# A change to a kernel

A Trainium2 kernel in Tile. Each change is traced through the code before it is run; then its result is given, and at the end why.

## The inputs

From the reference program:

~~~python
D_MODEL = 2048
BATCH = 1
SEQ = 512
DEPTH = 1
ATTN_HEAD_DIM = 64
D_ATTN = D_MODEL // 2
N_ATTN_HEADS = D_ATTN // ATTN_HEAD_DIM
ROT_DIM = ATTN_HEAD_DIM // 4
ROPE_THETA = 500000.0
DILATED_PATTERNS = ((128, 1), (512, 4), (2048, 16))
ATTN_BLOCK = 128
SSM_HEAD_DIM = 64
D_SSM = D_MODEL // 2
N_SSM_HEADS = D_SSM // SSM_HEAD_DIM
SSM_GROUPS = 4
SSM_STATE = 128
CONV_WIDTH = 4
SSD_CHUNK = 128
D_CONV = D_SSM + 2 * SSM_GROUPS * SSM_STATE
DT_MIN = 1e-3
DT_MAX = 1e-1
D_MIX = D_ATTN + D_SSM
D_IN = 3 * D_ATTN + D_SSM + D_CONV + N_SSM_HEADS
N_MEM = 256
N_CROSS_HEADS = 4
CROSS_HEAD_DIM = 128
D_CROSS = N_CROSS_HEADS * CROSS_HEAD_DIM
D_FF = 4 * D_MODEL
EPS = 1e-6
kernel_name = "hymba_ssd_dilated_attn_memxattn_sqrelu"
_drawn_inputs = setup_inputs
def setup_inputs(seed: int = 0) -> dict:
    key = jax.random.key(seed)
    ks = jax.random.split(key, 26)
    f32 = jnp.float32
    def nrm(k, shape, scale):
        return jax.random.normal(k, shape, f32) * scale
    def gain(k, shape):
        return 1.0 + 0.02 * jax.random.normal(k, shape, f32)
    dt0 = jnp.exp(jax.random.uniform(ks[9], (DEPTH, N_SSM_HEADS), f32, math.log(DT_MIN), math.log(DT_MAX)))
    return {
        "x": nrm(ks[0], (BATCH, SEQ, D_MODEL), 1.0),
        "mem": nrm(ks[1], (BATCH, N_MEM, D_MODEL), 1.0),
        "positions": jnp.broadcast_to(jnp.arange(SEQ, dtype=jnp.int32), (BATCH, SEQ)),
        "g_mix": gain(ks[2], (DEPTH, D_MODEL)),
        "w_in": nrm(ks[3], (DEPTH, D_MODEL, D_IN), D_MODEL ** -0.5),
        "g_q": gain(ks[4], (DEPTH, ATTN_HEAD_DIM)),
        "g_k": gain(ks[5], (DEPTH, ATTN_HEAD_DIM)),
        "g_attn_out": gain(ks[6], (DEPTH, D_ATTN)),
        "conv_w": nrm(ks[7], (DEPTH, CONV_WIDTH, D_CONV), CONV_WIDTH ** -0.5),
        "conv_b": nrm(ks[8], (DEPTH, D_CONV), 0.02),
        "dt_bias": dt0 + jnp.log(-jnp.expm1(-dt0)),
        "a_log": jnp.log(jax.random.uniform(ks[10], (DEPTH, N_SSM_HEADS), f32, 1.0, 16.0)),
        "d_skip": 1.0 + 0.1 * jax.random.normal(ks[11], (DEPTH, N_SSM_HEADS), f32),
        "g_ssm_out": gain(ks[12], (DEPTH, D_SSM)),
        "w_out": nrm(ks[13], (DEPTH, D_MIX, D_MODEL), D_MIX ** -0.5),
        "g_cross": gain(ks[14], (DEPTH, D_MODEL)),
        "g_mem": gain(ks[15], (DEPTH, D_MODEL)),
        "w_cq": nrm(ks[16], (DEPTH, D_MODEL, D_CROSS), D_MODEL ** -0.5),
        "w_ckv": nrm(ks[17], (DEPTH, D_MODEL, 2 * D_CROSS), D_MODEL ** -0.5),
        "g_cq": gain(ks[18], (DEPTH, CROSS_HEAD_DIM)),
        "g_ck": gain(ks[19], (DEPTH, CROSS_HEAD_DIM)),
        "w_co": nrm(ks[20], (DEPTH, D_CROSS, D_MODEL), D_CROSS ** -0.5),
        "g_mlp": gain(ks[21], (DEPTH, D_MODEL)),
        "w_up": nrm(ks[22], (DEPTH, D_MODEL, D_FF), D_MODEL ** -0.5),
        "w_down": nrm(ks[23], (DEPTH, D_FF, D_MODEL), D_FF ** -0.5),
    }
def setup_inputs(seed=0):
    import zlib
    import numpy as np
    out = dict(_drawn_inputs(seed))
    spreads = {}
    factors = {'g_q': 5.86,
     'g_k': 5.041,
     'g_attn_out': 5.111,
     'conv_b': 3.896,
     'g_ssm_out': 5.409,
     'g_cross': 8.0,
     'g_mem': 8.0,
     'g_cq': 8.0,
     'g_ck': 8.0,
     'g_mlp': 10.027}
    for name, (base, spread) in spreads.items():
        noise = np.random.default_rng([zlib.crc32(name.encode()), seed]).standard_normal(out[name].shape)
        drawn = base * np.exp(spread * noise) if base else spread * noise
        out[name] = jnp.asarray(drawn.astype(out[name].dtype))
    for name, factor in factors.items():
        out[name] = (out[name] * factor).astype(out[name].dtype)
    return out
~~~

## The kernel

This version passes the check below. Parts that the changes do not touch are left out, as marked.

~~~python
from contextlib import ExitStack
import numpy as np
import concourse.bass as bass
import concourse.tile as tile
from concourse import mybir
from concourse._compat import with_exitstack
F32 = mybir.dt.float32
F32R = mybir.dt.float32r
I32 = mybir.dt.int32
AF = mybir.ActivationFunctionType
OP = mybir.AluOpType
AX = mybir.AxisListType
S = 512
D = 2048
NT = 4
NK = 16
NH = 16
FF = 8192
FCH = 1024
EPS = 1e-6
MAGIC = 12582912.0
TWO_PI = 2.0 * np.pi
C_COL, C_ID, C_TRI, C_FREQ, C_SEL, C_ROW, C_MASK = 0, 192, 320, 448, 456, 472, 640
# ... lines 24 to 26 left out
def pack_vectors(inputs):
# ... lines 28 to 38 left out
    for name in ("g_q", "g_k", "dt_bias", "a_log"):
        n = inputs[name].shape[1]
        c[:, o:o + n] = inputs[name]
        o += n
    c[:, C_ID:C_ID + 128] = np.eye(128, dtype=np.float32)
    for col, dblk in enumerate((3, 2, 1, 0)):
        dist = dblk * 128 + i[:, None] - i[None, :]
        n = (((dist >= 0) & (dist <= 128)).astype(np.float64)
             + ((dist >= 0) & (dist % 4 == 0)) + ((dist >= 0) & (dist % 16 == 0)))
        c[:, C_MASK + col * 128:C_MASK + (col + 1) * 128] = np.where(n > 0, -np.log(np.maximum(n, 1)), 1e30)
    c[:, C_TRI:C_TRI + 128] = i[:, None] <= i[None, :]
    c[:, C_FREQ:C_FREQ + 8] = (500000.0 ** (-2.0 * np.arange(8) / 16.0)).astype(np.float32)
    c[:32, C_SEL:C_SEL + 16] = np.concatenate([np.eye(16), np.eye(16)])
    return c
def pack_rows(w, n):
    k, m = w.shape
    return np.ascontiguousarray(w.reshape(k // 256, 2, 128, m // n, n).transpose(3, 0, 2, 1, 4))
# ... lines 56 to 61 stand in the diff
    return {
        "vec": pack_vectors(inputs),
        "x": np.ascontiguousarray(inputs["x"][0]),
        "xT": np.ascontiguousarray(inputs["x"][0].T),
        "memT": np.ascontiguousarray(inputs["mem"][0].T.reshape(8, 2, 128, 256).transpose(0, 2, 1, 3)),
        "pos": np.ascontiguousarray(inputs["positions"][0].reshape(4, 128).T),
        "wqk": pack_rows(w[:, :2048], 512),
        "wv0": pack_rows(v[:, :320], 320),
        "wv1": pack_rows(v[:, 320:640], 320),
        "wv2": pack_rows(v[:, 640:], 400),
        "wzx": pack_cols(w[:, 3072:6144]),
        "wout": pack_rows(inputs["w_out"][0], 512),
# ... lines 74 to 95 stand in the diff
        return pp.tile([128, 512], F32, name=tag, tag=tag, bufs=MMB if tag == "mm" else 8 - MMB)
    def h3(ap, a):
        return ap.rearrange("p (a b) -> p a b", a=a)
    act.preload_act_table_set("natural_log_exp_and_others")
    cst = cp.tile([128, C_COLS], F32, name="cst")
    nc.sync.dma_start(cst[:, :C_ID], vec[:, :C_ID])
    ident = cst[:, C_ID:C_ID + 128]
    nmask = cst[:, C_MASK:C_MASK + 512]
# ... lines 104 to 109 stand in the diff
    for name, n in COL_VECTORS + (("w0", 16), ("w1", 16), ("w2", 16), ("w3", 16), ("d_skip", 8)):
        cols[name] = cst[:, o:o + n]
        o += n
    c_mix, c_cross, c_mem, c_mlp = (cols[n] for n in ("g_mix", "g_cross", "g_mem", "g_mlp"))
    c_attn, c_ssm, c_ck, c_cb, dsk = (cols[n] for n in ("g_attn_out", "g_ssm_out", "g_ck", "conv_b", "d_skip"))
# ... lines 115 to 117 left out
    def rsqrt(dst, ssq, n):
        w = ssq.shape[1]
        v, y, t = small(w, "v"), small(w, "y"), small(w, "t")
        dve.tensor_scalar(v, ssq, 1.0 / n, EPS, op0=OP.mult, op1=OP.add)
        act.activation(y, v, AF.Ln)
        act.activation(y, y, AF.Exp, scale=-0.5)
        dve.tensor_tensor(t, y, y, OP.mult)
        dve.scalar_tensor_tensor(t, t, -0.5, v, op0=OP.mult, op1=OP.mult)
        dve.scalar_tensor_tensor(dst, t, 1.5, y, op0=OP.add, op1=OP.mult)
# ... lines 127 to 130 left out
        act.activation(y, y, AF.Exp, scale=-0.5)
# ... lines 132 to 135 left out
    def split(src, w=512):
        hi, lo = big(F32R), big(F32R)
        act.activation(hi[:, :w], src, AF.Copy)
        dve.tensor_tensor(lo[:, :w], src, hi[:, :w].bitcast(F32), OP.subtract)
        return hi, lo
    def split_scaled(ps, col, w=512):
        hi, lo = big(F32R), big(F32R)
        act.activation(hi[:, :w], ps, AF.Copy, scale=col)
        dve.scalar_tensor_tensor(lo[:, :w], ps, col, hi[:, :w].bitcast(F32), op0=OP.mult, op1=OP.subtract)
        return hi, lo
    def load(src):
        a, n = src.shape[1], src.shape[2]
        raw = wp.tile([128, 1024], F32, name="wr", tag="wr", bufs=WR)[:, :a * n]
# ... lines 149 to 159 stand in the diff
        pe.matmul(ps, l[0], r[1], start=False, stop=False)
        pe.matmul(ps, l[1], r[0], start=False, stop=stop)
    def gemm_rows(acts, w, nt=NT, ahead=(), hooks=None):
        n, nk = w.shape[3], 2 * w.shape[0]
        ps = [bank("mm") for _ in range(nt)]
# ... lines 165 to 171 stand in the diff
                for t in range(nt):
                    ts = slice(t * 128, t * 128 + 128)
                    mm3(ps[t][:, :n], (acts[k + kk][0][:, ts], acts[k + kk][1][:, ts]),
                        (wh[:, kk, :], wl[:, kk, :]), k + kk == 0, k + kk == nk - 1)
        return ps
    def gemm_cols(acts, w):
        ps = bank("mm")
        nk = len(acts)
        for k in range(0, nk, 8):
            wh, wl = weights(w[k // 8])
            for kk in range(8):
                mm3(ps, (wh[:, kk, :], wl[:, kk, :]), acts[k + kk], k + kk == 0, k + kk == nk - 1)
        return ps
    def transposes(dst, srcs):
        for i, src in enumerate(srcs):
            pe.transpose(dst[:, i * 128:i * 128 + src.shape[0]], src, ident)
    def token_sums(sq, nt):
        p, s = bank(), small(nt, "ts")
        for t in range(nt):
# ... lines 191 to 212 stand in the diff
            act.activation(xt_raw[d], xt_raw[d], AF.Square)
            if d:
                dve.tensor_tensor(xt_raw[0], xt_raw[0], xt_raw[d], OP.add)
        for step in rope_steps[i]:
            step()
        if i == 6:
            act.activation(aneg, aneg, AF.Exp)
# ... lines 220 to 230 stand in the diff
    cqs = cp.tile([128, 1], F32, name="cqs")
    freq = cst[:, C_FREQ:C_FREQ + 8]
    ang, red, jk, sn, cs, zz = (small(32, n) for n in ("ang", "red", "jk", "sn", "cs", "zz"))
    def ts(out_, in_, a, b=None, op0=OP.mult, op1=OP.add):
        if b is None:
            return lambda: dve.tensor_scalar(out_, in_, a, None, op0=op0)
        return lambda: dve.tensor_scalar(out_, in_, a, b, op0=op0, op1=op1)
    def stt(out_, in0, sc, in1, op0=OP.mult, op1=OP.add):
        return lambda: dve.scalar_tensor_tensor(out_, in0, sc, in1, op0=op0, op1=op1)
    def tt(out_, in0, in1, op=OP.mult):
        return lambda: dve.tensor_tensor(out_, in0, in1, op)
    def cpy(out_, in_):
        return lambda: dve.tensor_copy(out_, in_)
    r_ = [ts(cqs, cols["g_cq"], 128.0 ** -0.5), ts(gq_b, gq_b, -(64.0 ** -0.5)), cpy(pos_f, pos_i),
# ... lines 245 to 253 left out
    p1 = 6.28125
    p2 = float(np.round((TWO_PI - p1) * 2.0 ** 21) / 2.0 ** 21)
    p3 = float(TWO_PI - p1 - p2)
    r_ += [stt(ang, jk, -pc, ang) for pc in (p1, p2, p3)]
    r_ += [ts(ang, ang, 0.25), tt(zz, ang, ang), ts(sn, zz, 1.0 / 362880.0)]
    r_ += [stt(sn, sn, cf, zz, OP.add, OP.mult) for cf in (-1.0 / 5040.0, 1.0 / 120.0, -1.0 / 6.0)]
    r_ += [stt(sn, sn, 1.0, ang, OP.add, OP.mult), ts(cs, zz, -1.0 / 3628800.0)]
    r_ += [stt(cs, cs, cf, zz, OP.add, OP.mult) for cf in (1.0 / 40320.0, -1.0 / 720.0, 1.0 / 24.0, -0.5)]
    r_ += [ts(cs, cs, 1.0, op0=OP.add)]
    for _ in range(2):
        r_ += [tt(zz, sn, sn), stt(sn, sn, 2.0, cs, OP.mult, OP.mult), ts(cs, zz, -2.0, 1.0)]
    r_ += [cpy(rope_c[:, :, i, :], h3(cs, 4)) for i in range(2)]
    r_ += [ts(rope_s[:, :, 0, :], h3(sn, 4), -1.0), cpy(rope_s[:, :, 1, :], h3(sn, 4))]
    n_ = -(-len(r_) // 6)
# ... lines 268 to 287 stand in the diff
            dve.tensor_tensor(q3, q3, g_b[:, None, :].to_broadcast([128, 8, 64]), OP.mult)
            q4 = q3[:, :, 0:16].rearrange("p h (a b) -> p h a b", a=2)
            ta, tb = small(128, "ta"), small(128, "tb")
            ta4 = ta.rearrange("p (h a b) -> p h a b", h=8, a=2)
            tb4 = tb.rearrange("p (h a b) -> p h a b", h=8, a=2)
            dve.tensor_tensor(ta4, q4, rope_c[:, t, None, :, :].to_broadcast([128, 8, 2, 8]), OP.mult)
            for i in range(2):
                dve.tensor_tensor(tb4[:, :, i, :], q4[:, :, 1 - i, :],
                                  rope_s[:, t, None, i, :].to_broadcast([128, 8, 8]), OP.mult)
            dve.tensor_tensor(q4, ta4, tb4, OP.add)
        for j in range(4):
            p = bank()
            transposes(p, [qn[t][:, j * 128:j * 128 + 128] for t in range(NT)])
            o = big()
# ... lines 302 to 310 left out
    for h0, nh, w in ((0, 5, wv0), (5, 5, wv1), (10, 6, wv2)):
        ps = gemm_rows(hT, w[0])
# ... lines 313 to 321 left out
    u, s1, z1, p1t = small(64, "u"), small(64, "s1"), small(64, "z1"), small(64, "p1")
    act.activation(u, dtrf, AF.Abs)
    act.activation(u, u, AF.Exp, scale=-1.0)
# ... lines 325 to 329 left out
    for kk in (17, 15, 13, 11, 9, 7, 5, 3):
        dve.scalar_tensor_tensor(p1t, p1t, 1.0 / kk, z1, op0=OP.add, op1=OP.mult)
    dve.scalar_tensor_tensor(p1t, p1t, 1.0, s1, op0=OP.add, op1=OP.mult)
# ... lines 333 to 359 left out
    O = []
    def attention(j):
        PT = {}
        for a in range(2):
            hs = slice(64 * a, 64 * a + 64)
            nmx, den = small(4, "nmx"), small(4, "den")
            P = []
            for t in range(NT):
# ... lines 368 to 374 left out
                act.activation(b[:, :n], b[:, :n], AF.Exp, scale=-1.0, bias=nmx[:, t:t + 1],
                               accum_out=den[:, t:t + 1])
            rd = small(4, "rd")
# ... lines 378 to 403 left out
        act.activation(e, src, AF.Exp, scale=-1.0)
        act.activation(e, e, AF.Ln, bias=onec)
        act.activation(e, e, AF.Exp, scale=-1.0)
        return e
    def conv(ps, ci):
        b, r_ = big(), big()
        dve.tensor_tensor(r_, ps, rb, OP.mult)
        act.activation(b, r_, AF.Identity, bias=c_cb[:, ci:ci + 1], scale=c_cw[3][:, ci:ci + 1])
        for s in range(1, 4):
            dve.scalar_tensor_tensor(b[:, s:], r_[:, :512 - s], c_cw[3 - s][:, ci:ci + 1], b[:, s:],
                                     op0=OP.mult, op1=OP.add)
# ... lines 415 to 417 left out
    BT, CT, BS, CB = {}, {}, {}, {}
    for j in range(8):
        attention(j)
        g = j // 2
        if j % 2 == 0:
# ... lines 423 to 428 stand in the diff
        BS[g] = big()
        act.activation(BS[g][:, :384], p[:, :384], AF.Copy)
        p = bank()
        for c in range(4):
            cs_ = slice(c * 128, c * 128 + 128)
            pe.matmul(p[:, cs_], BT[g][:, cs_], CT[g][:, cs_], start=True, stop=True)
        CB[g] = big()
        dve.tensor_tensor(h3(CB[g], 4), h3(p, 4), tri[:, None, :].to_broadcast([128, 4, 128]), OP.mult)
    def norm_cols(tiles, cols_, n):
        acc = None
        for b in tiles:
            q = big()
            act.activation(q, b, AF.Square)
            if acc is None:
                acc = q
            else:
                dve.tensor_tensor(acc, acc, q, OP.add)
        p = bank()
        pe.matmul(p, ones, acc, start=True, stop=True)
        r = rsqrt_bank(p, n)
# ... lines 449 to 454 stand in the diff
        zt = big()
        dve.tensor_tensor(zt, zp, rb, OP.mult)
        e = silu_gate(zt)
# ... lines 458 to 464 stand in the diff
        dve.tensor_tensor(v4(xdd[:, :384], 3), v4(p[:, :384], 3),
                          ddt[:, 0:3, 2 * j:2 * j + 2, None].to_broadcast([128, 3, 2, 64]), OP.mult)
        st = bank()
# ... lines 468 to 474 stand in the diff
                o = c * 128 + a * 64
                dve.scalar_tensor_tensor(H[:, o:o + 64], H[:, o - 128:o - 64], cdec[:, c, 2 * j + a:2 * j + a + 1],
                                         st[:, o:o + 64], op0=OP.mult, op1=OP.add)
        Wt, Ce = [], []
        for a in range(2):
# ... lines 480 to 489 stand in the diff
                    act.activation(w[:, cs_], bc[:, cs_], AF.Relu, bias=acs[:, c, h:h + 1], scale=-1.0)
                else:
                    dve.tensor_scalar(w[:, cs_], bc[:, cs_], acs[:, c, h:h + 1], 0.0, op0=OP.subtract, op1=OP.min)
            act.activation(w, w, AF.Exp, scale=-1.0 if a == 0 else 1.0)
            dve.tensor_tensor(w, w, CB[g], OP.mult)
            Wt.append(w)
            Ce.append(ce)
        y = bank()
        for c in range(4):
            cs_ = slice(c * 128, c * 128 + 128)
            for a in range(2):
                o = c * 128 + a * 64
                pe.matmul(y[64 * a:64 * a + 64, cs_], xd[:, o:o + 64], Wt[a][:, cs_], start=True, stop=c == 0)
            for a in range(2):
                o = c * 128 + a * 64
                if c:
                    pe.matmul(y[64 * a:64 * a + 64, cs_], H[:, o - 128:o - 64], Ce[a][:, cs_], start=False, stop=True)
        dve.scalar_tensor_tensor(xt, xt, dsk[:, j:j + 1], y, op0=OP.mult, op1=OP.add)
        dve.tensor_tensor(xt, xt, zt, OP.mult)
        return xt
    Y = []
    prev = None
    for j in range(9):
        if j < 8:
            xt = conv(gemm_cols(hT, wzx[8 + j]), j)
            zp = gemm_cols(hT, wzx[j])
        if prev:
            Y.append(ssd(j - 1, *prev))
            if j % 2 == 0:
# ... lines 519 to 632 stand in the diff
            transposes(p, [P[h, t][:, m * 128:m * 128 + 128] for t in range(NT)])
            b = big()
            if m:
                act.activation(b, p, AF.Copy)
# ... lines 637 to 679 stand in the diff
    import concourse.bacc as _bacc
    from concourse.bass_utils import run_bass_kernel_spmd as _run
    nc = _bacc.Bacc("TRN2", target_bir_lowering=False, num_devices=1)
    arrays, args = {}, []
    packed = pack({k: np.asarray(v) for k, v in inputs.items()})
    for name in _ARRAYS:
        a = packed[name]
        arrays[f"in_{name}_dram"] = a
        args.append(nc.dram_tensor(f"in_{name}_dram", a.shape, mybir.dt.from_np(a.dtype), kind="ExternalInput").ap())
    args.append(nc.dram_tensor("out_0_dram", (1, S, D), F32, kind="ExternalOutput").ap())
# ... lines 690 to 693 left out
~~~

## The check

Each version is built for the chip and then run in the instruction-level simulator with its race detector on. The run must end, and the outputs must be finite and agree with the reference within bounds. A version can fail by a data race, a semaphore race, a deadlock, NaN or inf, wrong values, a read of memory that it has not written, or a refusal by the build. The simulator fills memory that was never written with NaN and refuses most reads of bytes that still belong to an earlier tile. Tile gives a tile its slot at its first write; tiles of one tag take their slots in the order in which the code first writes them, while other ready work may be reordered; a deadlock over slots is found when the kernel is built.

## Change 1, to the kernel above

~~~diff
--- before.py
+++ after.py
@@ -56,6 +56,10 @@
 def pack_cols(w):
     k, m = w.shape
     return np.ascontiguousarray(w.reshape(k // 1024, 8, 128, m // 128, 128).transpose(3, 0, 2, 1, 4))
+def pack_up(w):
+    k, m = w.shape
+    t = w.reshape(k // 512, 2, 2, 128, m // 256, 2, 128).transpose(4, 0, 3, 5, 2, 1, 6)
+    return np.ascontiguousarray(np.stack([t[:, :, :, 1, 0], t[:, :, :, 0, 0], t[:, :, :, 0, 1], t[:, :, :, 1, 1]], axis=3))
 def pack(inputs):
     w = inputs["w_in"][0]
     v = np.concatenate([w[:, 2048:3072], w[:, 6144:6160]], axis=1)
@@ -74,22 +78,27 @@
         "wcq": pack_rows(inputs["w_cq"][0], 512),
         "wckv": pack_rows(inputs["w_ckv"][0], 512),
         "wco": pack_rows(inputs["w_co"][0], 512),
-        "wup": pack_cols(inputs["w_up"][0]),
+        "wup": pack_up(inputs["w_up"][0]),
         "wdown": pack_rows(inputs["w_down"][0], 512),
     }
 @with_exitstack
 def tile_layer(ctx, tc, vec, x, xT, memT_d, pos, wqk, wv0, wv1, wv2, wzx, wout, wcq, wckv, wco, wup, wdown,
-               out):
+               out, dump=None):
     nc = tc.nc
     act, dve, pe = nc.scalar, nc.vector, nc.tensor
     out = out[0]
     cp = ctx.enter_context(tc.tile_pool(name="cp", bufs=1))
     wp = ctx.enter_context(tc.tile_pool(name="wp", bufs=2))
-    bp = ctx.enter_context(tc.tile_pool(name="bp", bufs=NBUF))
+    dp = ctx.enter_context(tc.tile_pool(name="dp", bufs=1, space=bass.MemoryType.DRAM))
     sp = ctx.enter_context(tc.tile_pool(name="sp", bufs=4))
     pp = ctx.enter_context(tc.tile_pool(name="pp", bufs=8, space=bass.MemoryType.PSUM))
+    bp = ctx.enter_context(tc.tile_pool(name="bp", bufs=NBUF))
+    mixer = ExitStack()
+    bq = mixer.enter_context(tc.tile_pool(name="bq", bufs=NBUFQ))
     def big(dtype=F32):
         return bp.tile([128, 512], dtype, name="b", tag="b")
+    def scratch():
+        return bq.tile([128, 512], F32, name="q", tag="q")
     def small(w, name="s"):
         return sp.tile([128, w], F32, name=name, tag=f"s{w}", bufs=4 if w > 32 else 12)
     def bank(tag="aux"):
@@ -104,6 +113,8 @@
     tri = cst[:, C_TRI:C_TRI + 128]
     ones = cp.tile([128, 128], F32, name="ones")
     nc.gpsimd.memset(ones, 1.0)
+    for _ in range(WARM):
+        pe.matmul(bank()[:, :128], ones, ones, start=True, stop=True)
     onec = cp.tile([128, 1], F32, name="onec")
     nc.gpsimd.memset(onec, 1.0)
     cols, o = {}, C_COL
@@ -149,11 +160,12 @@
         nc.sync.dma_start(h3(raw, a), src)
         return raw, a, a * n
     def weights(src):
-        raw, a, n = src if isinstance(src, tuple) else load(src)
-        hi = wp.tile([128, 1024], F32R, name="wh", tag="wh", bufs=WH)[:, :n]
-        lo = wp.tile([128, 1024], F32R, name="wl", tag="wl", bufs=WH)[:, :n]
-        act.activation(hi, raw, AF.Copy)
-        dve.tensor_tensor(lo, raw, hi.bitcast(F32), OP.subtract)
+        with tc.high_priority(PRI):
+            raw, a, n = src if isinstance(src, tuple) else load(src)
+            hi = wp.tile([128, 1024], F32R, name="wh", tag="wh", bufs=WH)[:, :n]
+            lo = wp.tile([128, 1024], F32R, name="wl", tag="wl", bufs=WH)[:, :n]
+            act.activation(hi, raw, AF.Copy)
+            dve.tensor_tensor(lo, raw, hi.bitcast(F32), OP.subtract)
         return h3(hi, a), h3(lo, a)
     def mm3(ps, l, r, start, stop):
         pe.matmul(ps, l[0], r[0], start=start, stop=False)
@@ -165,7 +177,8 @@
         for k in range(0, nk, 2):
             if hooks:
                 hooks[0](k // 2)
-            wh, wl = weights(ahead[k // 2] if k // 2 < len(ahead) else w[k // 2])
+            ahd = ahead[k // 2] if k // 2 < len(ahead) else w[k // 2]
+            wh, wl = ahd if isinstance(ahd, tuple) and len(ahd) == 2 else weights(ahd)
             if hooks:
                 hooks[1](k // 2)
             for kk in range(2):
@@ -191,22 +204,35 @@
             pe.matmul(p[:, t:t + 1], sq[:, t * 128:t * 128 + 128], onec, start=True, stop=True)
         dve.tensor_copy(s, p[:, :nt])
         return s
-    xt_raw, ahead = [], []
+    xt_raw, ahead, ahead_1 = [], [], []
+    pos_i = cp.tile([128, 4], I32, name="pos_i")
+    first = wp.tile([128, 1024], F32, name="wr", tag="wr", bufs=WR)
+    ahead.append((first, 2, 1024))
     for d in range(NK):
         xt_raw.append(big())
         nc.sync.dma_start(xt_raw[d], xT[d * 128:d * 128 + 128, :])
-        if d % 4 == 1 and d < 12:
-            ahead.append(load(wqk[0, d // 4]))
+        if d < 2:
+            nc.sync.dma_start(first[:, d * 512:d * 512 + 512], wqk[0, 0, :, d])
+        elif d in (3, 5, 10, 13):
+            ahead.append(load(wqk[0, len(ahead)]))
         if d == 3:
+            nc.sync.dma_start(pos_i, pos)
             nc.sync.dma_start(cst[:, C_ID:], vec[:, C_ID:])
-    pos_i = cp.tile([128, 4], I32, name="pos_i")
-    nc.sync.dma_start(pos_i, pos)
     hT = []
     rx = cp.tile([128, 4], F32, name="rx")
+    rx2 = cp.tile([128, 4], F32, name="rx2")
     rb = cp.tile([128, 512], F32, name="rb")
     def split_h(i):
+        if i == 0:
+            hi = wp.tile([128, 1024], F32R, name="wh", tag="wh", bufs=WH)
+            lo = wp.tile([128, 1024], F32R, name="wl", tag="wl", bufs=WH)
+            ahead[0] = h3(hi, 2), h3(lo, 2)
         for d in range(2 * i, 2 * i + 2):
             hT.append(split_scaled(xt_raw[d], c_mix[:, d:d + 1]))
+            if i == 0:
+                w = slice(d * 512, d * 512 + 512)
+                act.activation(hi[:, w], first[:, w], AF.Copy)
+                dve.tensor_tensor(lo[:, w], first[:, w], hi[:, w].bitcast(F32), OP.subtract)
     sel = cp.tile([32, 16], F32R, name="sel")
     def first_chunk(i):
         for d in range(2 * i, 2 * i + 2):
@@ -220,11 +246,14 @@
             dve.tensor_scalar(aneg, aneg, -1.0, None, op0=OP.mult)
             dve.tensor_copy(sel, cst[0:32, C_SEL:C_SEL + 16])
         if i == 7:
-            rsqrt(rx, token_sums(xt_raw[0], NT), D)
-            p = bank()
-            for t in range(NT):
-                pe.transpose(p[:, t * 128:t * 128 + 128], rx[:, t:t + 1].to_broadcast([128, 128]), ident)
-            dve.tensor_copy(rb, p)
+            ahead_1.append(weights(wqk[1, 0]))
+    def token_norm():
+        rsqrt(rx, token_sums(xt_raw[0], NT), D)
+        dve.tensor_tensor(rx2, rx, rx, OP.mult)
+        p = bank()
+        for t in range(NT):
+            pe.transpose(p[:, t * 128:t * 128 + 128], rx[:, t:t + 1].to_broadcast([128, 128]), ident)
+        dve.tensor_copy(rb, p)
     pos_f = cp.tile([128, 4], F32, name="pos_f")
     rope_c = cp.tile([128, 4, 2, 8], F32, name="rope_c")
     rope_s = cp.tile([128, 4, 2, 8], F32, name="rope_s")
@@ -268,20 +297,24 @@
     rope_steps = [[], *(r_[i * n_:(i + 1) * n_] for i in range(6)), []]
     def qk_chunk(i, g_b, dst):
         if i:
-            ps = gemm_rows(hT, wqk[i])
+            ps = gemm_rows(hT, wqk[i], ahead=ahead_1 if i == 1 else ())
         else:
             with tc.manual_schedule():
                 ps = gemm_rows(hT, wqk[0], ahead=ahead, hooks=(split_h, first_chunk))
+            token_norm()
         sq = small(32, "sqh")
         qn = []
         for t in range(NT):
             q, b = big(), big()
             qn.append(q)
-            act.activation(q, ps[t], AF.Copy, scale=rx[:, t:t + 1])
+            act.activation(q, ps[t], AF.Copy)
             act.activation(b, q, AF.Square)
             dve.tensor_reduce(sq[:, t * 8:t * 8 + 8], h3(b, 8), AX.X, OP.add)
         rs = small(32, "rs")
+        rxb = rx[:, :, None].to_broadcast([128, 4, 8])
+        dve.tensor_tensor(h3(sq, 4), h3(sq, 4), rx2[:, :, None].to_broadcast([128, 4, 8]), OP.mult)
         rsqrt(rs, sq, 64)
+        dve.tensor_tensor(h3(rs, 4), h3(rs, 4), rxb, OP.mult)
         for t in range(NT):
             q3 = h3(qn[t], 8)
             dve.tensor_tensor(q3, q3, rs[:, t * 8:t * 8 + 8, None].to_broadcast([128, 8, 64]), OP.mult)
@@ -423,6 +456,7 @@
             BT[g] = conv(gemm_cols(hT, wzx[16 + g]), 8 + g)
         else:
             CT[g] = conv(gemm_cols(hT, wzx[20 + g]), 12 + g)
+    if dump: dump("O", O)
     for g in range(4):
         p = bank()
         transposes(p, [BT[g][:, c * 128:c * 128 + 128] for c in range(3)])
@@ -449,6 +483,7 @@
         for i, b in enumerate(tiles):
             dve.scalar_tensor_tensor(b, b, cols_[:, i:i + 1], r, op0=OP.mult, op1=OP.mult)
     norm_cols(O, c_attn, 1024)
+    if dump: dump("On", O)
     cat = [split(b) for b in O]
     def ssd(j, xt, zp):
         g = j // 2
@@ -458,7 +493,7 @@
         dve.tensor_tensor(zt, zt, e, OP.mult)
         p = bank()
         transposes(p, [xt[:, c * 128:c * 128 + 128] for c in range(4)])
-        xd, xdd = big(), big()
+        xd, xdd = scratch(), scratch()
         def v4(ap, n=4):
             return ap.rearrange("p (c h d) -> p c h d", c=n, h=2)
         dve.tensor_tensor(v4(xd), v4(p), dt[:, :, 2 * j:2 * j + 2, None].to_broadcast([128, 4, 2, 64]), OP.mult)
@@ -468,7 +503,7 @@
         for c in range(3):
             cs_ = slice(c * 128, c * 128 + 128)
             pe.matmul(st[:, cs_], BS[g][:, cs_], xdd[:, cs_], start=True, stop=True)
-        H = big()
+        H = scratch()
         act.activation(H[:, :128], st[:, :128], AF.Copy)
         for c in range(1, 3):
             for a in range(2):
@@ -480,10 +515,10 @@
             h = 2 * j + a
             bc = bank()
             pe.matmul(bc, sel[:, h:h + 1].to_broadcast([32, 128]), acsT, start=True, stop=True)
-            ce = big()
+            ce = scratch()
             act.activation(ce[:, 128:], bc[:, 128:], AF.Exp)
             dve.tensor_tensor(ce[:, 128:], ce[:, 128:], CT[g][:, 128:], OP.mult)
-            w = big()
+            w = scratch()
             for c in range(4):
                 cs_ = slice(c * 128, c * 128 + 128)
                 if a == 0:
@@ -519,114 +554,139 @@
                 g = (j - 1) // 2
                 norm_cols(Y[2 * g:2 * g + 2], c_ssm[:, 2 * g:2 * g + 2], 256)
         prev = (xt, zp)
+    if dump: dump("Yn", Y)
+    mixer.close()
+    wq = ctx.enter_context(tc.tile_pool(name="wq", bufs=WQ, reuse_waits="tile"))
     xres = {}
     ss2 = cp.tile([128, 16], F32, name="ss2")
     ss3 = cp.tile([128, 16], F32, name="ss3")
-    def residual_T(n, ss_, cols_, dst):
-        for t in range(NT):
-            q = big()
-            act.activation(q, xres[t, n], AF.Square, accum_out=ss_[:, 4 * t + n:4 * t + n + 1])
-        for i in range(4):
-            d = 4 * n + i
-            p = bank()
-            transposes(p, [xres[t, n][:, i * 128:i * 128 + 128] for t in range(NT)])
-            dst.append(split_scaled(p, cols_[:, d:d + 1]))
+    x2d = dp.tile([4, 4, 128, 512], F32, name="x2d")
+    x3d = dp.tile([4, 4, 128, 512], F32, name="x3d")
+    def residual(b, ps, t, n, ss_, dst):
+        q = big()
+        dve.tensor_tensor(b, b, ps, OP.add)
+        act.activation(q, b, AF.Square, accum_out=ss_[:, 4 * t + n:4 * t + n + 1])
+        act.dma_start(dst[t, n], b)
     cat += [split(b) for b in Y]
     x2T = []
     for n in range(4):
+        xr = []
         for t in range(NT):
-            xres[t, n] = big()
-            nc.sync.dma_start(xres[t, n], x[t * 128:t * 128 + 128, n * 512:n * 512 + 512])
+            xr.append(big())
+            nc.sync.dma_start(xr[t], x[t * 128:t * 128 + 128, n * 512:n * 512 + 512])
         ps = gemm_rows(cat, wout[n])
         for t in range(NT):
-            dve.tensor_tensor(xres[t, n], xres[t, n], ps[t], OP.add)
-        residual_T(n, ss2, c_cross, x2T)
+            residual(xr[t], ps[t], t, n, ss2, x2d)
+        for i in range(4):
+            p = bank()
+            transposes(p, [xr[t][:, i * 128:i * 128 + 128] for t in range(NT)])
+            x2T.append(split_scaled(p, c_cross[:, 4 * n + i:4 * n + i + 1]))
+        if dump: dump("x2_%d" % n, xr)
     def row_rstd(ss_):
-        s4, r = small(4, "s4"), cp.tile([128, 4], F32, name="rr", tag="rr", bufs=2)
+        s4, r, v = small(4, "s4"), cp.tile([128, 4], F32, name="rr", tag="rr", bufs=2), cp.tile([128, 4], F32, name="rv", tag="rv", bufs=2)
         dve.tensor_reduce(s4, h3(ss_, 4), AX.X, OP.add)
         rsqrt(r, s4, D)
-        return r
-    r2 = row_rstd(ss2)
-    ps = gemm_rows(x2T, wcq[0])
-    memT, msq = [], None
-    for d in range(0, NK, 2):
+        dve.tensor_scalar(v, s4, 1.0 / D, EPS, op0=OP.mult, op1=OP.add)
+        return r, v
+    def split_to(hi, lo, src):
+        act.activation(hi, src, AF.Copy)
+        dve.tensor_tensor(lo, src, hi.bitcast(F32), OP.subtract)
+    H0, H1 = slice(0, 256), slice(256, 512)
+    order = [wcq[0, 0]]
+    for k in range(8):
+        order += [wcq[0, k + 1] if k < 7 else wckv[0, 0], wco[k // 2, k % 2]]
+    order += [wckv[0, k] for k in range(1, 8)] + [wckv[1, k] for k in range(8)]
+    raws, wts, cow = [], [], []
+    def fetch():
+        if len(raws) < len(order):
+            raws.append(load(order[len(raws)]))
+    def take():
+        p = len(wts) + len(cow) // 2
+        if p == len(order):
+            return
+        if p % 2 or p > 16 or p == 0:
+            wts.append(weights(raws[p]))
+        else:
+            cow.extend(split(raws[p][0][:, i * 512:i * 512 + 512]) for i in range(2))
+        fetch()
+    def mms(ps, acts, i, k, nk):
+        wh, wl = wts[i]
+        for kk in range(2):
+            for t in range(len(ps)):
+                ts = slice(t * 128, t * 128 + 128)
+                mm3(ps[t], (acts[2 * k + kk][0][:, ts], acts[2 * k + kk][1][:, ts]), (wh[:, kk, :], wl[:, kk, :]),
+                    k + kk == 0, 2 * k + kk == 2 * nk - 1)
+    for _ in range(3):
+        fetch()
+    take()
+    r2, v2 = row_rstd(ss2)
+    memT, msq = [], []
+    def mem_unit(k):
         b = big()
-        nc.gpsimd.dma_start(h3(b, 2), memT_d[d // 2])
-        for i in range(2):
-            memT.append(split_scaled(b[:, 256 * i:256 * i + 256], c_mem[:, d + i:d + i + 1], 256))
+        nc.gpsimd.dma_start(h3(b, 2), memT_d[k])
+        mh, ml = big(F32R), big(F32R)
+        for i, m in enumerate((H0, H1)):
+            g = c_mem[:, 2 * k + i:2 * k + i + 1]
+            act.activation(mh[:, m], b[:, m], AF.Copy, scale=g)
+            dve.scalar_tensor_tensor(ml[:, m], b[:, m], g, mh[:, m].bitcast(F32), op0=OP.mult, op1=OP.subtract)
+            memT.append((mh[:, m], ml[:, m]))
         act.activation(b, b, AF.Square)
-        if msq is None:
-            msq = b
+        if k:
+            dve.tensor_tensor(msq[0], msq[0], b, OP.add)
         else:
-            dve.tensor_tensor(msq, msq, b, OP.add)
-    dve.tensor_tensor(msq[:, :256], msq[:, :256], msq[:, 256:], OP.add)
+            msq.append(b)
     rm = cp.tile([128, 2], F32, name="rm")
-    rsqrt(rm, token_sums(msq, 2), D)
-    def head_norm(src, nt):
-        sq = small(4 * nt, "hq")
-        for t in range(nt):
+    def mem_rstd():
+        rsqrt(rm, token_sums(msq[0], 2), D)
+    def rows_out(ps, r):
+        o = []
+        for t in range(len(ps)):
+            o.append(big())
+            act.activation(o[t], ps[t], AF.Copy, scale=r[:, t:t + 1])
+        return o
+    def head_sums(src):
+        sq = small(4 * len(src), "hq")
+        for t in range(len(src)):
             q = big()
             act.activation(q, src[t], AF.Square)
             dve.tensor_reduce(sq[:, 4 * t:4 * t + 4], h3(q, 4), AX.X, OP.add)
-        r = small(4 * nt, "hr")
+        return sq
+    def head_rstd(sq):
+        r = small(sq.shape[1], "hr")
         rsqrt(r, sq, 128)
-        for t in range(nt):
+        return r
+    def head_scale(src, r, ts_):
+        for t in ts_:
             dve.tensor_tensor(h3(src[t], 4), h3(src[t], 4),
                               r[:, 4 * t:4 * t + 4, None].to_broadcast([128, 4, 128]), OP.mult)
-    qc = []
-    for t in range(NT):
+    def head_T(src, h, col):
+        p = bank()
+        transposes(p, [b[:, h * 128:h * 128 + 128] for b in src])
+        o, n = big(), len(src) * 128
+        act.activation(o[:, :n], p[:, :n], AF.Copy, scale=col)
+        return o
+    P, qcT, kcT = {}, [], []
+    def scores(h, tp):
+        s = bank()
+        for i in range(2):
+            t = 2 * tp + i
+            pe.matmul(s[:, 256 * i:256 * i + 256], qcT[h][:, t * 128:t * 128 + 128], kcT[h][:, :256],
+                      start=True, stop=True)
+        nm, den = small(2, "nm"), small(2, "dn")
+        dve.tensor_reduce(nm, h3(s, 2), AX.X, OP.max, negate=True)
         b = big()
-        act.activation(b, ps[t], AF.Copy, scale=r2[:, t:t + 1])
-        qc.append(b)
-    head_norm(qc, NT)
-    qcT = []
-    for h in range(4):
-        p = bank()
-        transposes(p, [qc[t][:, h * 128:h * 128 + 128] for t in range(NT)])
-        b = big()
-        act.activation(b, p, AF.Copy, scale=cqs)
-        qcT.append(b)
-    psk = gemm_rows(memT, wckv[0], 2)
-    kc = []
-    for m in range(2):
-        b = big()
-        act.activation(b, psk[m], AF.Copy, scale=rm[:, m:m + 1])
-        kc.append(b)
-    head_norm(kc, 2)
-    kcT = []
-    for h in range(4):
-        p = bank()
-        transposes(p, [kc[m][:, h * 128:h * 128 + 128] for m in range(2)])
-        b = big()
-        act.activation(b[:, :256], p[:, :256], AF.Copy, scale=c_ck)
-        kcT.append(b)
-    P = {}
-    for h in range(4):
-        for tp in range(2):
-            s = bank()
-            for i in range(2):
-                t = 2 * tp + i
-                pe.matmul(s[:, 256 * i:256 * i + 256], qcT[h][:, t * 128:t * 128 + 128], kcT[h][:, :256],
-                          start=True, stop=True)
-            nm, den, rd = small(2, "nm"), small(2, "dn"), small(2, "rdc")
-            dve.tensor_reduce(nm, h3(s, 2), AX.X, OP.max, negate=True)
-            b = big()
-            for i in range(2):
-                act.activation(b[:, 256 * i:256 * i + 256], s[:, 256 * i:256 * i + 256], AF.Exp,
-                               bias=nm[:, i:i + 1], accum_out=den[:, i:i + 1])
-            dve.reciprocal(rd, den)
-            for i in range(2):
-                dve.tensor_scalar(b[:, 256 * i:256 * i + 256], b[:, 256 * i:256 * i + 256], rd[:, i:i + 1], None,
-                                  op0=OP.mult)
-                P[h, 2 * tp + i] = b[:, 256 * i:256 * i + 256]
-    psv = gemm_rows(memT, wckv[1], 2)
-    vc = []
-    for m in range(2):
-        b = big()
-        act.activation(b, psv[m], AF.Copy, scale=rm[:, m:m + 1])
-        vc.append(b)
-    OcT = []
-    for h in range(4):
+        for i in range(2):
+            act.activation(b[:, 256 * i:256 * i + 256], s[:, 256 * i:256 * i + 256], AF.Exp,
+                           bias=nm[:, i:i + 1], accum_out=den[:, i:i + 1])
+            P[h, 2 * tp + i] = b[:, 256 * i:256 * i + 256]
+        return h, tp, den
+    def normalize(h, tp, den):
+        rd = small(2, "rdc")
+        dve.reciprocal(rd, den)
+        for i in range(2):
+            p = P[h, 2 * tp + i]
+            dve.tensor_scalar(p, p, rd[:, i:i + 1], None, op0=OP.mult)
+    def probs_T(h):
         pt = []
         for m in range(2):
             p = bank()
@@ -637,43 +697,239 @@
             else:
                 dve.tensor_copy(b, p)
             pt.append(b)
-        p = bank()
+        return pt
+    def weighted(h, pt, vc):
+        p = bank("mm")
         for m in range(2):
             pe.matmul(p, vc[m][:, h * 128:h * 128 + 128], pt[m], start=m == 0, stop=m == 1)
-        OcT.append(split(p))
-    x3T = []
-    for n in range(4):
-        ps = gemm_rows(OcT, wco[n])
+        return split(p)
+    XF = []
+    def forms_T(n, xr):
+        for j in range(4):
+            p = bank("aux" if n % 2 else "mm")
+            transposes(p, [xr[t][:, j * 128:j * 128 + 128] for t in range(NT)])
+            xc = big()
+            act.activation(xc, p, AF.Copy, scale=c_mlp[:, 4 * n + j:4 * n + j + 1])
+            yield xc
+    def forms(xa, xb, hl, half):
+        f1, f2 = big(), big()
+        dve.tensor_tensor(f1[:, H0], xa[:, H1], xa[:, H0], OP.subtract)
+        dve.tensor_tensor(f1[:, H1], xb[:, H1], f1[:, H0], OP.subtract)
+        dve.tensor_tensor(f2[:, H0], xb[:, H1], xa[:, H1], OP.subtract)
+        dve.tensor_tensor(f2[:, H1], xb[:, H0], f1[:, H1], OP.subtract)
+        out_ = [tuple(a[:, half] for a in hl)]
+        split_to(*out_[0], xa[:, H0])
+        for src in (xb, f1, f2):
+            hl_ = split(src)
+            out_ += [tuple(a[:, H] for a in hl_) for H in (H0, H1)]
+        XF.append(out_)
+    def load_rows(n):
+        xr = []
         for t in range(NT):
-            dve.tensor_tensor(xres[t, n], xres[t, n], ps[t], OP.add)
-        residual_T(n, ss3, c_mlp, x3T)
-    r3 = row_rstd(ss3)
-    r3q = cp.tile([128, 4], F32, name="r3q")
-    dve.tensor_tensor(r3q, r3, r3, OP.mult)
-    def up(f):
-        res = []
+            xr.append(big())
+            nc.gpsimd.dma_start(xr[t], x2d[t, n])
+        return xr
+    def third_out(n, xr, ps):
+        xs = []
+        for t in range(NT):
+            dve.tensor_tensor(xr[t], xr[t], ps[t], OP.add)
+            xs.append(big())
+            act.activation(xs[t], xr[t], AF.Copy, scale=r2[:, t:t + 1])
+            act.dma_start(x3d[t, n], xr[t])
+        if dump: dump("x3_%d" % n, xr)
+        return xs
+    def third_sums(n, xr):
+        q = big()
+        for t in range(NT):
+            act.activation(q, xr[t], AF.Square, accum_out=ss3[:, 4 * t + n:4 * t + n + 1])
+    prods = ((0, 0, 0, H0), (1, 1, 0, H1), (2, 6, 1, H0), (3, 3, 1, H1), (4, 4, 2, H0), (5, 5, 2, H1), (6, 2, 3, H0))
+    adr = [dp.tile([128, 512], F32, name=f"a{f}") for f in range(FF // 128)]
+    def up_weights(f, q):
+        raw = wp.tile([128, 1024], F32, name="wr", tag="wr", bufs=WR)
+        nc.sync.dma_start(raw, wup[f, q].rearrange("p a b c -> p (a b c)"))
+        return f, q, raw
+    def up_forms(w):
+        f, q, raw = w
+        w21, w11, w12, w22 = (raw[:, 256 * i:256 * i + 256] for i in range(4))
+        hi = wp.tile([128, 1024], F32R, name="wh", tag="wh", bufs=WH)
+        sw = wq.tile([128, 1024], F32, name="sw", tag="sw")
+        shi = wq.tile([128, 1024], F32R, name="sh", tag="sh")
+        act.activation(hi[:, :768], raw[:, 256:], AF.Copy)
+        s1, s2, s3, s4 = (sw[:, 256 * i:256 * i + 256] for i in range(4))
+        dve.tensor_tensor(s1, w21, w22, OP.add)
+        dve.tensor_tensor(s2, s1, w11, OP.subtract)
+        dve.tensor_tensor(s3, w11, w21, OP.subtract)
+        dve.tensor_tensor(s4, w12, s2, OP.subtract)
+        act.activation(shi, sw, AF.Copy)
+        lo = wp.tile([128, 1024], F32R, name="wl", tag="wl", bufs=WH)
+        slo = wq.tile([128, 1024], F32R, name="sl", tag="sl")
+        dve.tensor_tensor(lo[:, :768], raw[:, 256:], hi[:, :768].bitcast(F32), OP.subtract)
+        dve.tensor_tensor(slo, sw, shi.bitcast(F32), OP.subtract)
+        wf = [tuple(h3(a[:, 256 * i:256 * i + 256], 2) for a in (hi, lo)) for i in range(3)]
+        return wf + [tuple(h3(a[:, 256 * i:256 * i + 256], 2) for a in (shi, slo)) for i in range(4)]
+    def up_bank(f):
+        return [bank("aux" if f % 2 else "mm") for _ in range(4)]
+    def up_products(ps, q, d, wf):
+        for wi, xi, b, H in prods:
+            w, xf = wf[wi], XF[2 * q + d][xi]
+            st, sp_ = q == 0 and d == 0 and H is H0, q == 3 and d == 1
+            pe.matmul(ps[b][:, H], w[0][:, d], xf[0], start=st, stop=False, skip_group_check=True)
+            pe.matmul(ps[b][:, H], w[0][:, d], xf[1], start=False, stop=False, skip_group_check=True)
+            pe.matmul(ps[b][:, H], w[1][:, d], xf[0], start=False, stop=sp_, skip_group_check=True)
+    def up_out(f, ps):
+        p1, p2, p4, p5, p6, p7, p3 = (ps[b][:, H] for _, _, b, H in prods)
+        s, u, oa, ob = big(), big(), big(), big()
+        act.activation(s[:, H0], p1, AF.Copy)
+        dve.tensor_tensor(oa[:, H0], p2, s[:, H0], OP.add)
+        dve.tensor_tensor(u[:, H0], p6, s[:, H0], OP.add)
+        dve.tensor_tensor(u[:, H1], p7, u[:, H0], OP.add)
+        dve.tensor_tensor(s[:, H1], p5, u[:, H0], OP.add)
+        dve.tensor_tensor(ob[:, H1], p5, u[:, H1], OP.add)
+        dve.tensor_tensor(ob[:, H0], p4, u[:, H1], OP.add)
+        dve.tensor_tensor(oa[:, H1], p3, s[:, H1], OP.add)
+        for i, o in enumerate((oa, ob)):
+            act.activation(o, o, AF.Relu)
+            act.activation(o, o, AF.Square)
+            act.dma_start(adr[2 * f + i], o)
+    c2 = cp.tile([128, 4], F32, name="c2")
+    uw, uf = [], []
+    with tc.manual_schedule():
+        ps = [bank("mm") for _ in range(NT)]
+        for k in range(8):
+            take()
+            mem_unit(k)
+            take()
+            mms(ps, x2T, k, k, 8)
+        psk = [bank() for _ in range(2)]
+        for k in range(8):
+            take()
+            if k == 0:
+                dve.tensor_tensor(msq[0][:, H0], msq[0][:, H0], msq[0][:, H1], OP.add)
+                qc = rows_out(ps, r2)
+            if k == 1:
+                sq = head_sums(qc)
+            if k == 2:
+                rq = head_rstd(sq)
+            if k in (3, 4):
+                head_scale(qc, rq, (2 * k - 6, 2 * k - 5))
+            if k == 5:
+                mem_rstd()
+            if k > 5:
+                qcT += [head_T(qc, h, cqs) for h in (2 * k - 12, 2 * k - 11)]
+            mms(psk, memT, 8 + k, k, 8)
+        pend = []
+        psv = [bank("mm") for _ in range(2)]
+        for k in range(8):
+            take()
+            if k == 0:
+                kc = rows_out(psk, rm)
+                sq = head_sums(kc)
+            if k == 1:
+                head_scale(kc, head_rstd(sq), range(2))
+                xr = [load_rows(0)]
+            if k == 3:
+                kcT += [head_T(kc, h, c_ck) for h in range(4)]
+            if k >= 4:
+                for tp in range(2):
+                    e = scores(k - 4, tp)
+                    if pend:
+                        normalize(*pend.pop())
+                    pend.append(e)
+            mms(psv, memT, 16 + k, k, 8)
+        normalize(*pend.pop())
+        vc = rows_out(psv, rm)
+        pt = [probs_T(0), probs_T(1)]
+        OcT = []
+        for h in range(4):
+            OcT.append(weighted(h, pt[h], vc))
+            if h < 2:
+                pt.append(probs_T(h + 2))
+        xr.append(load_rows(1))
+        uw += [up_weights(0, 0), up_weights(0, 1), up_weights(0, 2)]
+        def co(n, ps, k):
+            for t in range(NT):
+                mm3(ps[t], tuple(a[:, t * 128:t * 128 + 128] for a in OcT[k]), cow[4 * n + k], k == 0, k == 3)
+        for n in range(4):
+            ps = [bank("aux" if n % 2 else "mm") for _ in range(NT)]
+            co(n, ps, 0)
+            if n == 0:
+                uf += [up_forms(w) for w in uw[:2]]
+            elif n == 1:
+                uf.append(up_forms(uw[2]))
+            if n in (1, 3):
+                co(n, ps, 1)
+            if n:
+                xc = list(forms_T(n - 1, xs))
+                hl = big(F32R), big(F32R)
+                forms(xc[0], xc[1], hl, H0)
+                third_sums(n - 1, xr[n - 1])
+            if n in (1, 2):
+                xr.append(load_rows(n + 1))
+            if n in (0, 2):
+                co(n, ps, 1)
+            co(n, ps, 2)
+            if n > 1:
+                forms(xc[2], xc[3], hl, H1)
+            co(n, ps, 3)
+            xs = third_out(n, xr[n], ps)
+            if n == 1:
+                forms(xc[2], xc[3], hl, H1)
+        uw.append(up_weights(0, 3))
+        pu = up_bank(0)
+        for d in range(2):
+            up_products(pu, 0, d, uf[0])
+        xc = list(forms_T(3, xs))
+        hl = big(F32R), big(F32R)
+        forms(xc[0], xc[1], hl, H0)
+        third_sums(3, xr[3])
+        for d in range(2):
+            up_products(pu, 1, d, uf[1])
+        uf.append(up_forms(uw[3]))
+        forms(xc[2], xc[3], hl, H1)
+        for q in (2, 3):
+            for d in range(2):
+                up_products(pu, q, d, uf[q])
+    up_out(0, pu)
+    r3, _ = row_rstd(ss3)
+    dve.tensor_tensor(c2, r3, r3, OP.mult)
+    dve.tensor_tensor(c2, c2, v2, OP.mult)
+    for f in range(1, FF // 256):
+        ps = up_bank(f)
+        for q in range(4):
+            wf = up_forms(up_weights(f, q))
+            for d in range(2):
+                up_products(ps, q, d, wf)
+        up_out(f, ps)
+    acc = {}
+    for f in range(FF // FCH):
+        aT = []
         for i in range(FCH // 128):
-            ps = gemm_cols(x3T, wup[f * FCH // 128 + i])
-            b = big()
-            act.activation(b, ps, AF.Relu)
-            dve.scalar_tensor_tensor(b, ps, 0.0, b, op0=OP.max, op1=OP.mult)
-            res.append(split(b))
-        return res
-    def down(f, aT):
+            H = slice(i % 2 * 512, i % 2 * 512 + 512)
+            if f or i >= 4:
+                b, hi, lo = big(), big(F32R), big(F32R)
+            else:
+                if i % 2 == 0:
+                    wide = [wq.tile([128, 1024], dt_, name=n, tag=n) for n, dt_ in (("sw", F32), ("sh", F32R), ("sl", F32R))]
+                b, hi, lo = (w[:, H] for w in wide)
+            nc.sync.dma_start(b, adr[f * FCH // 128 + i])
+            split_to(hi, lo, b)
+            aT.append((hi, lo))
         for n in range(4):
+            if f == 0:
+                for t in range(NT):
+                    acc[t, n] = big()
+                    nc.sync.dma_start(acc[t, n], x3d[t, n])
             ps = gemm_rows(aT, wdown[n, f * FCH // 256:(f + 1) * FCH // 256])
             for t in range(NT):
-                dve.scalar_tensor_tensor(xres[t, n], ps[t], r3q[:, t:t + 1], xres[t, n], op0=OP.mult, op1=OP.add)
+                dve.scalar_tensor_tensor(acc[t, n], ps[t], c2[:, t:t + 1], acc[t, n], op0=OP.mult, op1=OP.add)
                 if f == FF // FCH - 1:
-                    nc.sync.dma_start(out[t * 128:t * 128 + 128, n * 512:n * 512 + 512], xres[t, n])
-    cur = up(0)
-    for f in range(FF // FCH):
-        nxt = up(f + 1) if f + 1 < FF // FCH else None
-        down(f, cur)
-        cur = nxt
-NBUF = 80
-WR, WH = 3, 2
+                    nc.sync.dma_start(out[t * 128:t * 128 + 128, n * 512:n * 512 + 512], acc[t, n])
+NBUF = 66
+NBUFQ = 12
+WR, WH, WQ = 3, 2, 2
 MMB = 4
+WARM = 12
+PRI = 100
 _ARRAYS = ("vec", "x", "xT", "memT", "pos", "wqk", "wv0", "wv1", "wv2", "wzx", "wout", "wcq", "wckv", "wco",
            "wup", "wdown")
 def kernel(**inputs):
~~~

### Trace

1. The diff, hunk by hunk.
- `pack_up` gives a new layout for `wup`.
- Pools: `dp` in DRAM; `bp` falls from 80 to 66; `bq` has 12 slots, closed by `mixer.close()`; `wq` then opens with three tags of 2 slots.
- Twelve warm-up matmuls into aux banks.
- `weights` gains `high_priority`; `gemm_rows` accepts ready-made pairs.
- The first weight chunk arrives in halves and is split in `split_h`; `ahead_1` is added.
- `token_norm` moves after the first gemm; `rx2` enters the head norm.
- `ssd` temporaries move to `bq`.
- x2 and x3 go through DRAM tiles.
- Cross attention, output projection and the first up block become one `manual_schedule` block.
- Up becomes a seven-product block algorithm, with activations kept in `adr`; down reads them back.

2. Does the new front end supply its operands? `split_h(0)` runs as `hooks[0](0)` and sets `ahead[0]` to a pair before `ahd = ahead[k // 2]` reads it. The other entries are 3-tuples, so `len(ahd) == 2` separates the cases. Loads 3 and 4 of tag `wr` (3 slots) wait for chunks 0 and 1. Chunk 0 needs only xT 0 and 1 and `first`, all queued earlier, so the sync queue advances. `ahead_1` takes the `wh` slot of chunk 6, whose matmuls precede it.

3. Is the deferred `rx` algebra right? q is now unscaled. Its squared sums are multiplied by `rx2`, and `rs` is multiplied by `rx` after `rsqrt`. That equals the old head norm. `rx` is written by `token_norm`, called before the first `sq` use.

4. Space: `bq` takes 12 x 2 KiB = 24 KiB. `wq` takes 3 x 2 x 4 KiB = 24 KiB, so the exchange is even. `bp` plus `bq` is 156 KiB against 160 before. Space holds on what is shown.

5. Do 66 `b` slots last through `ssd`? hT holds 32, `cat` 16, CT, BS and CB 12, which is 60. At the second `ssd` there are also Y0, two xt tiles, zt and e: 65. Group 0 then frees three. Some tiles of the attention part lie in left-out lines, so that peak cannot be formed.

6. Do the algebra and the layout of up agree? `pack_up` splits k as q*512 + d*256 + block*128 + p, and stacks w21, w11, w12, w22. XF[2q+d] is built from blocks 4q+2d and 4q+2d+1. The forms are B11, B21, B22, T1, T2, T3 and B21-T2. Products 0 to 6 pair A11·B11, A12·B21, A22·(B21-T2), S1·T1, S2·T2, S3·T3, S4·B22. `up_out` forms C11 = p1+p2, C12 = p1+p6+p5+p3, C21 = p1+p6+p7+p4, C22 = p1+p6+p7+p5. This is correct. Each vector add takes only one PSUM input, as the Trainium skill's PSUM page requires.

7. Does a half-bank group lose its sum? Only the first H0 matmul of a bank has `start=True`; H1 comes after it with `start=False`. The Trainium skill (PSUM) says the start clears the whole bank's bits, and a later non-start matmul overwrites where they are clear. H1 therefore begins properly, and no second start intervenes.

8. Scaling: xs carries r2, so the squared result needs r3² / r2². `v2` is the mean square plus EPS, which is 1/r2², and `c2` is r3²·v2. The values agree.

9. Does `take` keep its indices? p0 and odd p up to 15 give wts 0 to 8; even p from 2 to 16 give `cow`; p 17 to 31 give wts 9 to 23. The first loop's trip k reads wts[k] while wts[k+1] is made, so two `wh` slots suffice. The last trip of the third loop has p = 32 and returns. `cow[4*n+k]` matches `wco[k // 2, k % 2]`.

10. Banks in the output projection: n = 0 and 2 use mm, 1 and 3 use aux, and `forms_T(n - 1)` uses the other parity. All four banks of that parity were drained by `third_out(n - 1)`. At n = 3 the live `b` tiles stay under 66, because finished `cow` and `OcT` tiles leave. This closes.

11. How many weight-form tiles are live in that loop? `up_forms` takes one slot each of `wh`, `wl`, `sw`, `sh`, `sl`, and returns views of hi, lo, shi and slo. With `WR, WH, WQ = 3, 2, 2`, each tag has two slots. By n = 0 wts[22] and wts[23] have been consumed by the last `mms`, so `uf += [up_forms(w) for w in uw[:2]]` takes both slots of `wh`, `wl`, `sh` and `sl`.

12. At n = 1, `uf.append(up_forms(uw[2]))` asks for a third. Its first write is `act.activation(hi[:, :768], raw[:, 256:], AF.Copy)`, which needs the `wh` slot of uf[0]. What frees it? The only readers of uf[0]'s returned views are the matmuls of `up_products(pu, 0, d, uf[0])`, after the n loop. So the ScalarE write waits for those PE matmuls.

13. Can those matmuls run while the write waits? They need XF[0] and XF[1]. XF[0] comes from `forms(xc[0], xc[1], hl, H0)`, whose xc tiles are written by `act.activation(xc, p, AF.Copy, ...)` in `forms_T(0, xs)`. That ScalarE copy stands in the same n = 1 trip, after `up_forms(uw[2])`. The Trainium skill (PSUM page) states that the ScalarE queue is strict FIFO. A copy queued behind the blocked write never starts, XF[0] is never made, uf[0] is never read, and the slot is never released. The cycle is: ACT write of the third `hi`, release of uf[0], PE products of q = 0, XF[0], ACT copy behind that write.

14. Could reordering save it? Ordinary scheduling may move the independent copies ahead. These lines stand under `with tc.manual_schedule():`, which by its name and the hand interleaving keeps the written order on each engine. Even a `sh` slot alone would close the same cycle, since uf[0] and uf[1] hold both. By contrast `uf.append(up_forms(uw[3]))` stands after `up_products(pu, 1, ...)`, where slots would be free; uf[2] has no such position.

15. Remaining places: in down, f = 0 uses two `wide` sets for i = 0 to 3, matching two `wq` slots. Later f needs 24 `b` tiles beside 16 of `acc`, and two sets make 64. DRAM tiles `x2d`, `x3d` and `adr` are written before they are read.

16. Weighing: algebra, banks and indices close. The one fault is the third `up_forms` with two slots per tag while both holders are read only later, under a fixed order. It would be met when the kernel is built, before any value exists. The doubt is whether the manual order is strict. The forecast is a deadlock over slots.

Verdict before the run: it deadlocks (chance of passing: 13 in 100).

### Result

The version deadlocked.

~~~text
DeadlockException: Deadlock detected!
Tile wr_8995 (needed by I-8996, InstDMACopy from kernel.py::749) is waiting for a slot of tag 'wr' (without tag= or offset=, a tile's tag is its name) of pool 'wp' (bufs=3); all of that tag's slots are held by wr_8083, wr_8637, wr_8938.
Tile wh_8195 (needed by I-8198, InstActivation from kernel.py::757) is waiting for a slot of tag 'wh' (without tag= or offset=, a tile's tag is its name) of pool 'wp' (bufs=2); all of that tag's slots are held by wh_8101, wh_8114.
Tile mm_8343 (needed by I-8347, InstMatmult from kernel.py::171) is waiting for a slot of tag 'mm' (without tag= or offset=, a tile's tag is its name) of pool 'pp' (bufs=4); all of that tag's slots are held by mm_8220, mm_8227, mm_8234, mm_8241.
If the tiles on a line above must be live at the same time, raise bufs= for their tag or give some of them another tag.
  line 946, in kernel: with tile.TileContext(nc) as tc:
~~~

## Trying a fix

Steps 11 to 13 found it: wh_8195 is the third `up_forms`, wh_8101 and wh_8114 belong to uf[0] and uf[1]; mm_8343 and wr_8995 wait downstream. The repair must place that call after the q = 0 products, which free uf[0]; every smaller tag count stays.

~~~diff
--- before.py
+++ after.py
@@ -855,6 +855,4 @@
             if n == 0:
                 uf += [up_forms(w) for w in uw[:2]]
-            elif n == 1:
-                uf.append(up_forms(uw[2]))
             if n in (1, 3):
                 co(n, ps, 1)
@@ -879,4 +877,5 @@
         for d in range(2):
             up_products(pu, 0, d, uf[0])
+        uf.append(up_forms(uw[2]))
         xc = list(forms_T(3, xs))
         hl = big(F32R), big(F32R)
~~~

XF[0] and XF[1] are complete before the products that free uf[0], so the third set waits only on earlier work; the fourth likewise follows the uf[1] products. Order in `uf` is unchanged. Raw uw[2] stays longer, but uw[3] takes uw[0]'s slot. The recounted `b` peak is about 60 of 66 until `up_out` begins. Later stages, never reached by the first run, carry the remaining risk. Chance of passing: 83 in 100.

The patched version passed the check.

The pass confirms the cycle and the order of the patched lines; the patched version was not run on a chip. The patch cures the fault for the check and gives up preparing the third weight set during the output projection. The try's "must" is too strong: three slots for each of these tags would break the cycle too. That was not tried. Raising `WH` and `WQ` to 3 costs 20 KiB per partition and takes `bp`, `wp` and `wq` together to 204 KiB, before `cp` and `sp`, so `NBUF` might have to fall. The try's "about 60 of 66 until `up_out` begins" holds inside the manual block: step 5 counts 65 earlier.

## Why change 1 failed

The rule comes from the slot counts and the written order: a third tile of a two-slot tag needs an earlier tile's last reader to be able to run before it. Before the change, `gemm_rows` and `gemm_cols` made each weight pair directly before the matmuls that read it, so no pair was held for work that came later.

On a chip. The build stops while the instructions are being ordered, so no program exists and nothing reaches a chip.

The trace in hindsight. The forecast was right. Steps 11 to 13 decided it.

Step 2's "needs only" leaves out `c_mix`, which `split_h` also reads; its load is queued before those of xT, so the step's conclusion stands.

Step 14 took strict order from the name `manual_schedule`; the deadlock and the pass after the move both fit that reading. Step 10's "stay under 66" was stated without a count; the peak in that loop is 58. Step 5's attention peak rested on left-out lines. The patched version's pass shows that 66 slots suffice in both places, and that the algebra of steps 6 to 8 agrees with the reference within the bounds.

To carry over. When tiles are written ahead of their readers, count the tiles of each tag held before the first reader. Then check that the last reader of the slot being reused does not depend, directly or through other work, on the new tile or a later tile of its tag. Where the order on each engine is fixed, it must also not depend on work that stands after the new tile's first write on the same engine.
